# A change to a kernel

A Trainium2 kernel in Tile. Each change is traced through the code before it is run; then its result is given, and at the end why.

## The inputs

From the reference program:

~~~python
D_MODEL = 1024
BATCH = 1
SEQ = 512
DEPTH = 2
BLOCK = 128
HEAD_DIM = 64
N_BRANCH = 4
BRANCH_WIDTH = 512
EPS = 1e-6
A_HEADS = 8
IDX_HEADS = 8
IDX_DIM = 32
TOPK_MAX = 256
B_GROUPS = ((128, 1), (512, 4), (2048, 16))
B_HEADS = 8
C_HEADS = 8
C_NOPE = 64
C_ROPE = 32
C_V = 64
C_Q_LORA = 256
C_KV_LORA = 128
ROPE_THETA = 10000.0
D_HEADS = 8
D_KV_HEADS = 2
D_WINDOW = 128
NUM_BUCKETS = 32
MAX_DISTANCE = 2048
N_BIAS_HEADS = A_HEADS + len(B_GROUPS) * B_HEADS + D_HEADS
A_SIZES = (A_HEADS * HEAD_DIM, A_HEADS * HEAD_DIM, A_HEADS * HEAD_DIM, BRANCH_WIDTH,
           IDX_HEADS * IDX_DIM, IDX_DIM, IDX_HEADS)
B_SIZES = (len(B_GROUPS) * B_HEADS * HEAD_DIM,) * 3 + (BRANCH_WIDTH,)
C_SIZES = (C_Q_LORA, C_KV_LORA, C_ROPE, BRANCH_WIDTH)
D_SIZES = (D_HEADS * HEAD_DIM, D_KV_HEADS * HEAD_DIM, D_KV_HEADS * HEAD_DIM, BRANCH_WIDTH)
GATE_SIZES = (D_MODEL,) * N_BRANCH
IN_GROUPS = (A_SIZES, B_SIZES, C_SIZES, D_SIZES, GATE_SIZES)
def setup_inputs(seed: int = 0) -> dict:
    key = jax.random.key(seed)
    ks = jax.random.split(key, 16)
    f32 = jnp.float32
    def normal(k, shape, scale):
        return jax.random.normal(k, shape, f32) * scale
    def gain(k, shape):
        return 1.0 + 0.05 * jax.random.normal(k, shape, f32)
    return {
        'x': normal(ks[0], (BATCH, SEQ, D_MODEL), 1.0),
        'norm_gain': gain(ks[1], (DEPTH, D_MODEL)),
        'w_in': normal(ks[2], (DEPTH, D_MODEL, N_IN), D_MODEL ** -0.5),
        'qk_gain_a': gain(ks[3], (DEPTH, 2, HEAD_DIM)),
        'qk_gain_b': gain(ks[4], (DEPTH, 2, HEAD_DIM)),
        'qk_gain_c': gain(ks[5], (DEPTH, 2, C_NOPE + C_ROPE)),
        'qk_gain_d': gain(ks[6], (DEPTH, 2, HEAD_DIM)),
        'c_q_gain': gain(ks[7], (DEPTH, C_Q_LORA)),
        'c_kv_gain': gain(ks[8], (DEPTH, C_KV_LORA)),
        'w_q_b': normal(ks[9], (DEPTH, C_Q_LORA, C_HEADS * (C_NOPE + C_ROPE)), C_Q_LORA ** -0.5),
        'w_kv_b': normal(ks[10], (DEPTH, C_KV_LORA, C_HEADS * (C_NOPE + C_V)), C_KV_LORA ** -0.5),
        'sinks': normal(ks[11], (DEPTH, D_HEADS), 0.5),
        'rel_bias': normal(ks[12], (NUM_BUCKETS, N_BIAS_HEADS), 0.1),
        'w_branch': normal(ks[13], (DEPTH, N_BRANCH, BRANCH_WIDTH, D_MODEL), BRANCH_WIDTH ** -0.5),
        'w_out': normal(ks[14], (DEPTH, D_MODEL, D_MODEL), D_MODEL ** -0.5),
    }
def setup_inputs(seed=0):
    import zlib
    import numpy as np
    out = dict(_drawn_inputs(seed))
    spreads = {}
    factors = {'norm_gain': 2.729,
     'qk_gain_a': 8.0,
     'qk_gain_b': 8.0,
     'qk_gain_c': 8.0,
     'qk_gain_d': 8.0,
     'c_q_gain': 8.0,
     'c_kv_gain': 8.0,
     'sinks': 8.0,
     'rel_bias': 4.858}
    for name, (base, spread) in spreads.items():
        noise = np.random.default_rng([zlib.crc32(name.encode()), seed]).standard_normal(out[name].shape)
        drawn = base * np.exp(spread * noise) if base else spread * noise
        out[name] = jnp.asarray(drawn.astype(out[name].dtype))
    for name, factor in factors.items():
        out[name] = (out[name] * factor).astype(out[name].dtype)
    return out
~~~

## The kernel

This version passes the check below. Parts that the changes do not touch are left out, as marked.

~~~python
import math
from contextlib import ExitStack, nullcontext
import numpy as np
import concourse.bass as bass
import concourse.tile as tile
from concourse import mybir
F32 = mybir.dt.float32
F32R = mybir.dt.float32r
BF = mybir.dt.bfloat16
I32 = mybir.dt.int32
AF = mybir.ActivationFunctionType
OP = mybir.AluOpType
# ... lines 13 to 15 left out
D = 1024
S = 512
KT = D // 128
NT = S // 128
EPS = 1e-6
NEG = -1e30
BIG = 3e38
# ... lines 23 to 29 left out
OFF_G = OFF_D + 1280
Z_OFF = (OFF_A + 1536, OFF_B + 4608, OFF_C + 416, OFF_D + 768)
SEG_A = SEG_C = 0
SEG_D, SEG_G0, SEG_G1, SEG_G2 = 640, 1024, 1408, 1664
SEG_LEN = 1920
SEG_W = {SEG_A: 640, SEG_D: 384, SEG_G0: 384, SEG_G1: 256, SEG_G2: 256}
C_ROW = 40
PK = 160
R_CQ, R_CQS, R_CK, R_CKS = 27, 59, 91, 123
# ... lines 39 to 48 stand in the diff
         "ew": 24, "wd": 24, "wt": 24, "mn": 8, "tot": 8}
FIXED = {"w": 2048, "wr": 1024, "M": 2048, "xn": 8192, "rp": 8, **SMALL}
FIXED_F32 = ("wr", "M", *SMALL)
FIXED_F32R = ("w", "xn", "rp")
def chunk_cols(job):
    kind = job[0]
    r = np.arange
    if kind == "idx":
        return np.concatenate([OFF_A + 2048 + r(296), OFF_C + 384 + r(32)])
    if kind == "cin":
        return OFF_C + r(384)
    if kind == "pair":
        br, p = job[1], job[2]
        if br == BR_A:
# ... lines 63 to 73 left out
    kind = job[0]
    if kind in ("idx", "cin", "pair", "qk2", "d0", "d1"):
# ... lines 76 to 102 left out
def plan():
# ... lines 104 to 106 left out
        for _ in range(min(n, len(merges))):
            m = merges.pop(0)
            w.append(m)
    for i, br in enumerate(ORDER):
# ... lines 111 to 119 left out
        for p in range(4):
            if br == BR_B:
                for g in range(3):
# ... lines 123 to 126 left out
                    fill(next(n))
                w += [("mix", p)]
                continue
            if br == BR_D:
                w += [("z", br, p), ("attD", p)]
            elif br == BR_A:
                w += [("pair", br, p), ("z", br, p), ("attA", p)]
            else:
                if p % 2 == 0:
                    w += [("cq", p // 2)]
                w += [("ckv", p), ("z", br, p), ("attC", p)]
            fill(next(n))
            w += [("y", br, p)]
            if i < 3 and ORDER[i + 1] == BR_C and p == CIN_AT:
                w += [("cin",)]
        if i < 3:
            merges += [("merge", br, j) for j in range(8)]
# ... lines 144 to 153 left out
XLOAD = 2
MASK_POOL = 1
BOTH = (0, 1, 0, 0)
SQ_POOL = 7
NORM_AT = 7
PV64 = 1
D0_AT = 3
GAIN_POOL = 1
CLS_POOL = 0
# ... lines 163 to 168 stand in the diff
    table, off = [], 0
    for job in JOBS:
        for s in job_slots(job):
            n = sum(len(c) for _, _, c in s)
            table.append((job, s, off, n))
            off += n
    return table, off
SLOTS, WTOT = slot_table()
def t5_bucket(d):
    d = np.maximum(d, 0)
    logd = np.log(np.maximum(d, 1).astype(np.float32) / np.float32(16))
    large = 16 + (logd / np.float32(math.log(2048 / 16)) * np.float32(16)).astype(np.int32)
    return np.where(d < 16, d, np.minimum(large, 31))
def bias_onehot():
    oh = np.zeros((33, SEG_LEN), np.float32)
# ... lines 184 to 193 left out
    seg(SEG_G1, 256, 4 * (127 - u), 127 - u >= 0)
    seg(SEG_G2, 256, 4 * (127 - u), (127 - u >= 0) & ((127 - u) % 4 == 0))
    return oh
def rope_tables():
    half = 16
    freq = np.float32(10000.0) ** (-np.arange(half, dtype=np.float32) / np.float32(half))
    ang = np.arange(S, dtype=np.float32)[:, None] * freq[None, :].astype(np.float32)
    c, s = np.cos(ang).astype(np.float32), np.sin(ang).astype(np.float32)
    cos = np.concatenate([c, c], 1).reshape(NT, 128, 32).transpose(1, 0, 2)
# ... lines 203 to 209 stand in the diff
                sel[b + 2 * g + h, g, h * 64:(h + 1) * 64] = 1.0
    return sel
def build(ctx, tc, A, depth=2, dump=None):
    nc = tc.nc
    pe, ve, ac, gp, sy = nc.tensor, nc.vector, nc.scalar, nc.gpsimd, nc.sync
    cp = ctx.enter_context(tc.tile_pool(name="const", bufs=1))
    sp = ctx.enter_context(tc.tile_pool(name="sb", bufs=1))
    pp = ctx.enter_context(tc.tile_pool(name="ps", bufs=1, space=PSUM))
    dp = ctx.enter_context(tc.tile_pool(name="dr", bufs=1, space=DRAM))
# ... lines 219 to 226 left out
    def T(shape, dt, tag, pool=None):
        uid[0] += 1
        if tag in ring:
            slots = ring[tag]
            slots[0] += 1
            v = slots[1][(slots[0] - 1) % BUFS[tag]]
            if len(shape) == 2:
                return v
            names = "abcdefg"[:len(shape) - 1]
            return v.rearrange(f"p ({' '.join(names)}) -> p {' '.join(names)}",
                               **{x: m for x, m in zip(names[1:], shape[2:])})
        return (pool or sp).tile(shape, dt, name=f"{tag}_{uid[0]}", tag=tag, bufs=BUFS[tag])
    def ps_acc():
        return T([128, 512], F32, "acc", pp)
    def ps_s():
        return T([128, 512], F32, "S", pp)
    def ps_t(dt=F32):
        return T([128, 512], dt, "T", pp)
    def ps_o():
        return T([128, 512], F32, "T", pp)
    mm = pe.matmul
    def m_tiles():
        return [T([128, KT // 2, S], F32, "M") for _ in range(2)]
    cbuf = cp.tile([128, 3172 + fixed_size(FIXED_F32)], F32, name="cbuf")
    cbufr = cp.tile([128, 1152 + fixed_size(FIXED_F32R)], F32R, name="cbufr")
    fixed(cbuf, 3172, FIXED_F32)
    fixed(cbufr, 1152, FIXED_F32R)
    xt = m_tiles()
# ... lines 255 to 262 stand in the diff
    ve.memset(mhalf, -0.5)
    ac.activation(mhalf[:, :1], mhalf[:, :1], AF.Copy)
    gdram = dp.tile([C_ROW + 1, SEG_LEN], F32, name="gdram")
    def late_consts():
        with tc.issue_after(wdma[0].ins):
            sy.dma_start(idf, A["ident"])
# ... lines 269 to 275 stand in the diff
        sy.dma_start(rb, A["relb"])
        rhl = T([128, 1024], F32R, "qk")[:33, :2 * (C_ROW + 1)].rearrange("p (e c) -> p e c", e=2)
        ve.tensor_copy(rhl[:, 0], rb)
        ve.tensor_tensor(rhl[:, 1], rb, rhl[:, 0], op=OP.subtract)
        for i in range(4):
            oh = T([128, 512], F32, "tmp")[:33, :480]
            sy.dma_start(oh, A["onehot"][:, i * 480:(i + 1) * 480])
            ohr = T([128, 1024], F32R, "qk")[:33, :480]
            ac.copy(ohr, oh)
            o = ps_t()
            for e in range(2):
                mm(o[:C_ROW + 1, :480], rhl[:, e], ohr, start=e == 0, stop=e == 1)
            gs = T([128, 512], F32, "th")[:C_ROW + 1, :480]
            ve.tensor_copy(gs, o[:C_ROW + 1, :480])
            sy.dma_start(gdram[:, i * 480:(i + 1) * 480], gs)
    def load_bias(row, seg, n):
        b = T([128, 512], F32, "bias")[:, :n]
        g = gdram[row:row + 1, seg:seg + SEG_W[seg]]
        with tc.issue_after(wdma[0].ins):
# ... lines 295 to 297 left out
    def rsqrt(eng, r, ss, n, scale, eps=EPS):
        y = T([128, 8], F32, "nx")[:, :n]
        ins = eng.tensor_scalar(y, ss, scale, eps, op0=OP.mult, op1=OP.add)
        gp.tensor_tensor(r, y, mhalf[:, :n], op=OP.pow)
        return ins
    def layer(l, xt):
# ... lines 304 to 313 left out
        def next_slot(job, pin=lambda ins: ins):
# ... lines 315 to 317 left out
            raw = T([128, 1024], F32, "wr")[:, :n]
            wdma[0] = pin(sy.dma_start(raw, wbase[l, :, off:off + n]))
            hl = T([128, 2, 1024], F32R, "w")
            h, lo = hl[:, 0, :n], hl[:, 1, :n]
            pin(ac.copy(h, raw))
            lcnt[0] += LO_POOL.get(job[0], 0)
            e = ve
            if lcnt[0] >= 1:
                lcnt[0] -= 1
                e = gp
            pin(e.tensor_tensor(lo, raw, h, op=OP.subtract))
# ... lines 329 to 337 stand in the diff
                src = xt[kt // 4][:, kt % 4]
                g = pk[:, kt:kt + 1]
                pin(ac.activation(xg[kt][:, 0], src, AF.Copy, scale=g))
                last[1] = pin(ve.scalar_tensor_tensor(xg[kt][:, 1], src, g, xg[kt][:, 0], op0=OP.mult, op1=OP.subtract))
            def square(kt):
                src = xt[kt // 4][:, kt % 4]
                if kt == 0:
                    pin(ac.activation(sqa, src, AF.Square))
                else:
                    sq = T([128, 512], F32, "sq")
                    last[0] = pin(ac.activation(sq, src, AF.Square))
                    pin((gp if l == 0 and kt < SQ_POOL else ve).tensor_tensor(sqa, sqa, sq, op=OP.add))
            def load(k0, n):
                if l == 0:
                    pin(sy.dma_start(xt[k0 // 4][:, k0 % 4:k0 % 4 + n], A["xT"][:, k0:k0 + n]))
            load(0, 1)
            for i in range(4):
                if l == 0:
# ... lines 356 to 359 left out
                    slots.append(next_slot(("idx",), pin))
# ... lines 361 to 369 left out
            else:
                slots = [next_slot(("idx",)) for _ in range(4)]
            return xg, sqa, slots
        pin = tc.keep_in_program_order if l == 0 else lambda ins: ins
        last = [None, None]
        xg, sqa, idx_slots = gain_parts()
# ... lines 376 to 386 left out
        ve.tensor_tensor(rl, r2, rh, op=OP.subtract)
        dg = T([128, 2, 512], F32R, "dg")
# ... lines 389 to 407 left out
        def t_bank(slots, w, t, x=None):
            x = x or [xhl[:, :, kt] for kt in range(KT)]
            o = ps_acc()
            ts = slice(t * 128, (t + 1) * 128)
            for kt in range(KT):
                h, lo = slots[kt // 2]
                a = (kt % 2) * w
                xs = [x[kt][:, e, ts] for e in range(2)]
                mm(o[:, :w], xs[0], h[:, a:a + w], start=kt == 0, stop=False)
                mm(o[:, :w], xs[0], lo[:, a:a + w], start=False, stop=False)
                mm(o[:, :w], xs[1], h[:, a:a + w], start=False, stop=kt == KT - 1)
            return o
        def t_banks(slots, w, x):
            os = [ps_acc() for _ in range(NT)]
            for kt in range(KT):
                h, lo = slots[kt // 2]
                a = (kt % 2) * w
                for t, o in enumerate(os):
                    ts = slice(t * 128, (t + 1) * 128)
                    with tc.issue_after(norm_mm.ins) if kt >= NORM_AT else nullcontext():
                        mm(o[:, :w], x[kt][:, 0, ts], h[:, a:a + w], start=kt == 0, stop=False)
                        mm(o[:, :w], x[kt][:, 0, ts], lo[:, a:a + w], start=False, stop=False)
                        mm(o[:, :w], x[kt][:, 1, ts], h[:, a:a + w], start=False, stop=kt == KT - 1)
            return os
        def f_bank(parts, mh, ml, w=S):
            o = ps_acc()
            n = len(parts)
            for kt, (h, lo) in enumerate(parts):
                mm(o[:, :w], h, mh[kt], start=kt == 0, stop=False)
                mm(o[:, :w], h, ml[kt], start=False, stop=False)
                mm(o[:, :w], lo, mh[kt], start=False, stop=kt == n - 1)
            return o
        xhs = [xh[:, kt] for kt in range(KT)]
        xls = [xl[:, kt] for kt in range(KT)]
        def split_ps(hi, lo, src, scale=None):
            if scale is None:
                ac.copy(hi, src)
                ve.tensor_tensor(lo, src, hi, op=OP.subtract)
            else:
                ac.activation(hi, src, AF.Copy, scale=scale)
                ve.scalar_tensor_tensor(lo, src, scale, hi, op0=OP.mult, op1=OP.subtract)
        def u4():
# ... lines 450 to 457 stand in the diff
            env["d0"] = []
            for i in range(4):
                with ExitStack() as es:
                    if l == 0:
                        for j in last if i >= D0_AT else last[:2]:
                            es.enter_context(tc.issue_after(j.ins))
                    env["d0"].append(next_slot(("d0",)))
            for t in range(NT):
                o = evac(banks[t], 328, r2[:, t:t + 1])
                gp.tensor_copy(iw[:, t], o[:, 288:296])
                gp.tensor_copy(cpe[:, t], o[:, 296:328])
                kb = o[:, None, 256:288].to_broadcast([128, 2, 32])
                ac.copy(ikx[:, t, 0], kb)
                ve.tensor_tensor(ikx[:, t, 1], kb, ikx[:, t, 0], op=OP.subtract)
                if t == 0:
                    continue
                iqxx = T([128, 8, 2, 2, 32], F32R, "qk")
                for hh in range(2):
                    iqx = iqxx[:, 4 * hh:4 * hh + 4]
                    qb = o[:, hh * 128:hh * 128 + 128].rearrange("p (h d) -> p h d", h=4)
                    qb = qb[:, :, None, :].to_broadcast([128, 4, 2, 32])
                    ac.copy(iqx[:, :, :, 0, :], qb)
                    ve.tensor_tensor(iqx[:, :, :, 1, :], qb, iqx[:, :, :, 0, :], op=OP.subtract)
                    p = ps_t(F32R)
                    for h in range(4):
                        pe.transpose(p[:, h * 128:(h + 1) * 128], iqx[:, h], idr)
# ... lines 484 to 491 stand in the diff
            p = ps_t(F32R)
            for t in range(NT):
                pe.transpose(p[:, t * 128:(t + 1) * 128], ikx[:, t], idr)
            ac.copy(ikT, p)
            sc = [cbuf[:, a:a + n] for a, n in ((1440, 256), (1696, 384), (2080, 512))]
            for qb in range(1, NT):
                n = (qb + 1) * 128
                s0 = sc[qb - 1][:, :n]
                for h in range(8):
                    p = ps_s()
                    mm(p[:, :n], iqT[h][:, qb * 128:(qb + 1) * 128], ikT[:, :n], start=True, stop=True)
                    rl = T([128, 512], F32, "P")
                    ac.activation(rl[:, :n], p[:, :n], AF.Relu)
                    if h == 0:
                        ve.tensor_scalar(s0, rl[:, :n], iw[:, qb, 0:1], None, op0=OP.mult)
                    else:
                        ve.scalar_tensor_tensor(s0, rl[:, :n], iw[:, qb, h:h + 1], s0, op0=OP.mult, op1=OP.add)
                gp.affine_select(s0[:, n - 128:], s0[:, n - 128:], pattern=[[-1, 128]], compare_op=OP.is_ge, fill=NEG,
                                 base=0, channel_multiplier=1)
            return sc
        def topk_rounds(sc, notsel):
            for qb in range(1, NT):
                n = (qb + 1) * 128
                wk = sc[qb - 1][:, :n]
                for i in range(TOPK // 8):
                    mx = T([128, 8], F32, "mx")
                    ve.max(mx, wk)
                    ve.match_replace(wk, mx, wk, -BIG)
                    if i == TOPK // 8 - 1:
                        ve.tensor_scalar(notsel[qb - 1][:, :n], wk, -BIG, NEG, op0=OP.not_equal, op1=OP.mult)
                    yield
        def topk_after(ins, n=1):
            with tc.issue_after(ins.ins):
                for _ in range(n):
                    next(env["topk"], None)
        def evac(o, n, scale=1.0):
            raw = T([128, 512], F32, "raw")[:, :n]
# ... lines 529 to 533 left out
        def norm_heads(o, n, scale=1.0):
            o = evac(o, n * 64, scale)
            sq = T([128, 512], F32, "ssq")[:, :n * 64]
# ... lines 537 to 541 left out
            qn = T([128, 512], F32, "qh")[:, :n * 64].rearrange("p (h d) -> p h d", h=n)
            ins = ve.tensor_tensor(qn, o.rearrange("p (h d) -> p h d", h=n), r[:, :, None].to_broadcast([128, n, 64]),
                                   op=OP.mult)
            return qn, ins
        def heads_out(dst, qns, h0, gain=None, perm=False):
# ... lines 547 to 567 left out
        def do_pair(job):
            br = job[1]
# ... lines 570 to 574 left out
            for t in range(NT):
# ... lines 576 to 578 left out
                qn, last = norm_heads(o, 4)
# ... lines 580 to 586 left out
        def do_qk2(job):
            slots = [next_slot(job) for _ in range(4)]
            qns = []
            for t in range(NT):
                qn, last = norm_heads(t_bank(slots, 512, t), 8)
# ... lines 592 to 594 left out
        def do_dilated(job, qns):
# ... lines 596 to 610 left out
            pv = p.rearrange("p (t h d) -> p t h d", t=NT, h=2)
            split_ps(vv[:, :, :, 0:64], vv[:, :, :, 64:128], pv)
            return uq, ks, vv
        def do_d():
# ... lines 615 to 619 left out
            for t in range(NT):
                o = t_bank(slots, 384, t, x=xg)
                r = r2[:, t:t + 1]
                qn, last = norm_heads(o, 4, r)
# ... lines 624 to 636 left out
        def do_cin():
            slots = [next_slot(("cin",)) for _ in range(4)]
            cx = [T([128, 8 * 128], F32, "PT").rearrange("p (t d) -> p t d", t=NT), T([128, 1024], F32, "qk")[:, :NT * 128].rearrange("p (t d) -> p t d", t=NT)]
            for t in range(NT):
                o = evac(t_bank(slots, 384, t), 384)
                sq = T([128, 512], F32, "ssq")[:, :384]
# ... lines 643 to 652 left out
            cT = [[x[:, e] for x in cTt] for e in range(2)]
# ... lines 654 to 682 left out
        def do_cq(p, cT):
            h, lo = next_slot(("cq", p))
            qcs = []
            for t in range(NT):
# ... lines 687 to 689 left out
                ts = slice(t * 128, (t + 1) * 128)
# ... lines 691 to 697 left out
                sq = T([128, 512], F32, "ssq")[:, :384]
# ... lines 699 to 710 left out
        def do_cpair(p, cT, qcs):
# ... lines 712 to 714 left out
            for t in range(NT):
                if t % 2 == 0:
                    kc = T([128, 512], F32, "kc").rearrange("p (t h d) -> p t h d", t=2, h=2)[..., :96]
                ts = slice(t * 128, (t + 1) * 128)
                o = ps_acc()
                mm(o[:, :256], cT[0][2][:, ts], h[:, :256], start=True, stop=False)
                mm(o[:, :256], cT[0][2][:, ts], lo[:, :256], start=False, stop=False)
                mm(o[:, :256], cT[1][2][:, ts], h[:, :256], start=False, stop=True)
                split_ps(vv[:, t, :, 0:64], vv[:, t, :, 64:128], o[:, 128:256].rearrange("p (h d) -> p h d", h=2))
                o = evac(o, 128)
                sq = T([128, 512], F32, "ssq")[:, :128]
                ac.activation(sq, o, AF.Square)
                ss = T([128, 8], F32, "nss")[:, :2]
                ve.tensor_reduce(ss, sq.rearrange("p (h d) -> p h d", h=2), axis=AX.X, op=OP.add)
                gp.tensor_tensor(ss, ss, kpe[:, t, 32:33].to_broadcast([128, 2]), op=OP.add)
                r = T([128, 8], F32, "nr")[:, :2]
                rsqrt(gp, r, ss, 2, 1.0 / 96)
                ve.tensor_tensor(kc[:, t % 2, :, 0:64], o.rearrange("p (h d) -> p h d", h=2),
                                 r[:, :, None].to_broadcast([128, 2, 64]), op=OP.mult)
                gp.tensor_tensor(kc[:, t % 2, :, 64:96], kpe[:, t, None, 0:32].to_broadcast([128, 2, 32]),
                                 r[:, :, None].to_broadcast([128, 2, 32]), op=OP.mult)
                if t % 2 == 0:
                    continue
                hf = t // 2
                cs = slice(hf * 256, hf * 256 + 256)
                for u, x, i0, g in ((uq, qcs[hf], 2 * (p % 2), None), (uk, kc, 0, par[:96, 3:4])):
                    pt = ps_t()
                    for i in range(2):
                        for j in range(2):
                            pe.transpose(pt[:96, (2 * i + j) * 128:(2 * i + j + 1) * 128], x[:, j, i0 + i], idf)
                    for i in range(2):
                        split_ps(u[i][:96, 0, cs], u[i][:96, 1, cs], pt[:96, i * 256:(i + 1) * 256], g)
            return uq, uk, vv
        STEPS = {
            "full": [[(0, 0, 0, 1), (128, 1, 0, 2)], [(0, 2, 0, 3)], [(0, 3, 0, 4)]],
            "band": [[(0, 0, 0, 1), (128, 1, 0, 2)], [(0, 2, 1, 2), (256, 3, 2, 2)]],
            "class": [[(0, 0, 0, 1), (128, 1, 1, 1), (256, 2, 2, 1), (384, 3, 3, 1)]],
        }
        def scores(kind, step, qk, bias, nm, den, mask, sink, both):
            s = ps_s()
            o = 0
# ... lines 756 to 773 stand in the diff
                sa, sb = src[qb]
                if kind == "full":
                    bs = bias[:, 512 - n:512]
                    if mask is not None and qb > 0:
                        bm = T([128, 512], F32, "bm")[:, :n]
                        (gp if MASK_POOL else ve).tensor_tensor(bm, bs, mask(qb, n), op=OP.add)
                        bs = bm
                else:
                    bs = bias[:, 256 - n:256]
                if sb is not None:
                    bm = T([128, 512], F32, "bm")[:, :n]
                    ve.tensor_tensor(bm, sb, bs, op=OP.add)
                    bs = bm
                ve.tensor_tensor_reduce(p[:, off:off + n], sa, bs, op0=OP.add, op1=OP.min,
                                        scale=-1.0, scalar=BIG if sink is None else sink[1],
                                        accum_out=nm[:, qb:qb + 1])
                ac.activation(p[:, off:off + n], p[:, off:off + n], AF.Exp, bias=nm[:, qb:qb + 1], scale=-1.0,
                              accum_out=den[:, qb:qb + 1])
            return p
        def norm_p(step, p, nm, den, sink):
            q0, q1 = step[0][1], step[-1][1] + 1
            if sink is not None:
                es = T([128, 4], F32, "es")
                ac.activation(es[:, q0:q1], nm[:, q0:q1], AF.Exp, bias=sink[0], scale=1.0)
                ve.tensor_tensor(den[:, q0:q1], den[:, q0:q1], es[:, q0:q1], op=OP.add)
            rd = T([128, 4], F32, "rd")
            ve.reciprocal(rd[:, q0:q1], den[:, q0:q1])
# ... lines 801 to 848 stand in the diff
                            q0 = (2 * hf + e) * 128
                            n = (2 - e) * 128
                            ops = [(0, 128, ph), (0, 128, pl)]
# ... lines 852 to 879 stand in the diff
                return ac.copy(nat_view(dst[a:a + 64], perm), perm_view(o[:64], perm))
            tmp = T([128, 512], F32, "tmp")
            ac.copy(tmp[a:a + 64], o[b:b + 64])
            return ve.tensor_tensor(dst[a:a + 64], o[a:a + 64], tmp[a:a + 64], op=OP.add)
        def do_z(n, p):
            h, lo = next_slot(("z", n, p))
            o = f_bank([(h[:, k * 128:(k + 1) * 128], lo[:, k * 128:(k + 1) * 128]) for k in range(KT)], xhs, xls)
            th = T([128, 512], F32, "th")
            ac.activation(th, o, AF.Tanh, scale=0.5)
            sz = T([128, 512], F32, "sz")
            ve.scalar_tensor_tensor(sz, th, 1.0, o, op0=OP.add, op1=OP.mult)
            return sz
        def y_out(y):
            yy = T([128, 2, 512], F32R, "y")
            ac.copy(yy[:, 0], y)
# ... lines 895 to 897 left out
        def do_merge(n, ft, ys):
            slots = [next_slot(("merge", n, ft)) for _ in range(2)]
# ... lines 900 to 903 left out
            th = T([128, 512], F32, "th")
            ac.activation(th, g, AF.Tanh, scale=0.5)
            o = f_bank([part(8 + j) for j in range(4)], [y[0] for y in ys], [y[1] for y in ys])
            if ft // 4 not in merged:
                merged[ft // 4] = T([128, KT // 2, S], F32, "M")
            m = merged[ft // 4][:, ft % 4]
            if ft not in started:
                started.add(ft)
                ve.scalar_tensor_tensor(m, th, 1.0, o, op0=OP.add, op1=OP.mult)
            else:
                tm = T([128, 512], F32, "tmp")
                ve.scalar_tensor_tensor(tm, th, 1.0, o, op0=OP.add, op1=OP.mult)
                ve.tensor_tensor(m, m, tm, op=OP.add)
        def head_stack(uq, ks, h, hk=None):
            k = ks[h if hk is None else hk]
            def f(qb, k0, n):
                q = uq[:, h, qb * 128:(qb + 1) * 128]
                return [(q, k[:, e, k0:k0 + n]) for e in range(2)]
            def both(qb):
                return [(uq[:, h, qb * 128:(qb + 1) * 128], k[:, :, qb * 128:(qb + 1) * 128])]
# ... lines 924 to 934 stand in the diff
            nm, den = nat[:, :, :, 0, :], nat[:, :, :, 1, :]
            mn = T([128, NT, 2], F32, "mn")
            ve.tensor_tensor(mn, nm[:, 0], nm[:, 1], op=OP.min)
            ve.tensor_tensor(mn, mn, nm[:, 2], op=OP.min)
            ew = T([128, 3, NT, 2], F32, "ew")
            for g in range(3):
                ve.tensor_tensor(ew[:, g], mn, nm[:, g], op=OP.subtract)
            ac.activation(ew, ew, AF.Exp)
            wd = T([128, 3, NT, 2], F32, "wd")
            for g in range(3):
                ve.tensor_tensor(wd[:, g], ew[:, g], den[:, g], op=OP.mult)
            tot = T([128, NT, 2], F32, "tot")
            ve.tensor_tensor(tot, wd[:, 0], wd[:, 1], op=OP.add)
            ve.tensor_tensor(tot, tot, wd[:, 2], op=OP.add)
# ... lines 949 to 952 left out
            pt = ps_s()
            for t in range(NT):
                pe.transpose(pt[:6, t * 128:(t + 1) * 128], wt[:, t].rearrange("p g h -> p (g h)"), idf)
            ac.copy(wrow[0:6], pt[:6])
            ve.tensor_tensor(wrow[32:38], pt[:6], wrow[0:6], op=OP.subtract)
            s = T([128, 512], F32, "s")
            for g in range(3):
                o = ps_s()
                mm(o, sel[:, g], wrow, start=True, stop=True)
                if g == 0:
                    ve.tensor_tensor(s, o, sg[0], op=OP.mult)
                else:
                    ve.tensor_tensor(sg[g], o, sg[g], op=OP.mult)
                    ve.tensor_tensor(s, s, sg[g], op=OP.add)
            return s
        ys = [[None] * 4 for _ in range(4)]
# ... lines 969 to 971 left out
        for w in PLAN:
# ... lines 973 to 990 left out
            elif kind == "attB":
                p, g = w[1:]
                uq, ks, vv = env["pair"]
                if g == 0:
                    stt_ = T([128, 3, NT, 2, 2], F32, "st")
                    nat = T([128, 3, NT, 2, 2], F32, "nat")
                    env["nat", p], env["sg", p] = nat, [T([128, 512], F32, "G") for _ in range(3)]
                dst = stt_ if g else nat
# ... lines 999 to 1002 left out
                if g:
                    sd = T([128, 16], F32, "sd", dp)
                    sy.dma_start(sd, stt_[:, g].rearrange("p t a h -> p (t a h)"))
                    sv = sd.rearrange("p (t e) -> (p t) e", e=4).rearrange("(t j) e -> j t e", j=128)
# ... lines 1007 to 1012 left out
            elif kind == "cin":
                cT = do_cin()
# ... lines 1015 to 1018 left out
            elif kind == "attC":
# ... lines 1020 to 1022 left out
                def qk_c(h):
                    def f(qb, k0, n):
                        q = [uq[h][:96, e, qb * 128:(qb + 1) * 128] for e in range(2)]
                        k = [uk[h][:96, e, k0:k0 + n] for e in range(2)]
                        return [(q[0], k[0]), (q[0], k[1]), (q[1], k[0])]
                    def both(qb):
                        ts = slice(qb * 128, (qb + 1) * 128)
                        return [(uq[h][:96, 0, ts], uk[h][:96, :, ts]), (uq[h][:96, 1, ts], uk[h][:96, 0, ts])]
# ... lines 1031 to 1035 left out
            elif kind == "attA":
# ... lines 1037 to 1039 left out
                att_pair(BR_A, "full", p, lambda h: head_stack(uq, ks, h), lambda h: lambda kb: vv[:, kb, h],
                         lambda h: load_bias(2 * p + h, SEG_A, 512), True, False, s, st("nm"), st("den"),
                         mask=lambda h: lambda qb, n: notsel[qb - 1][:, :n])
# ... lines 1043 to 1045 left out
            elif kind == "attD":
# ... lines 1047 to 1049 left out
                last = att_pair(BR_D, "band", p, lambda h: head_stack(uqs[p], ks, h, p // 2), lambda h: lambda kb: vv[:, kb, p // 2],
                         lambda h: load_bias(32 + 2 * p + h, SEG_D, 256), True, False, s, st("nm"), st("den"),
                         sink=lambda h: (pk[:, 19 + 2 * p + h:20 + 2 * p + h], nsink[:, 2 * p + h:2 * p + h + 1]))
# ... lines 1053 to 1069 left out
            elif kind == "out":
                ft = w[1]
                h, lo = next_slot(w)
                xr = T([128, 512], F32, "xr")
# ... lines 1074 to 1078 left out
                xn = T([128, 512], F32, "tmp") if xnew is None else xnew[ft // 4][:, ft % 4]
# ... lines 1080 to 1083 left out
    for l in range(1, depth):
        xsrc.append(dp.tile([128, KT, S], F32, name=f"x{l}"))
    for l in range(depth):
        xt = layer(l, xt)
def host_arrays(inp, depth=2):
# ... lines 1089 to 1092 left out
    for l in range(depth):
        src = {"w_in": g["w_in"][l], "w_q_b": g["w_q_b"][l], "w_kv_b": g["w_kv_b"][l], "w_out": g["w_out"][l]}
# ... lines 1095 to 1106 left out
        for i, nm in enumerate(("qk_gain_a", "qk_gain_b", "qk_gain_d")):
# ... lines 1108 to 1139 left out
~~~

## The check

Each version is built for the chip and then run in the instruction-level simulator with its race detector on. The run must end, and the outputs must be finite and agree with the reference within bounds. A version can fail by a data race, a semaphore race, a deadlock, NaN or inf, wrong values, a read of memory that it has not written, or a refusal by the build. The simulator fills memory that was never written with NaN and refuses most reads of bytes that still belong to an earlier tile. Tile gives a tile its slot at its first write; tiles of one tag take their slots in the order in which the code first writes them, while other ready work may be reordered; a deadlock over slots is found when the kernel is built. The race detector takes semaphore waits and drains, with what follows from them, as order. Queue order serves between TensorE's matmuls and transposes, except in the row-tile case below; on another engine it does not order a compute instruction's write after an earlier compute instruction's read, whatever the distance. It also counts as data races, when nothing orders them, two engines on one PSUM bank and 32-partition quadrant, reads included; two matmuls from different row tiles of one tiling mode into one bank and quadrant; and two Pool instructions in which different Q7 cores both read or both write the same 16 partitions, the cores being counted from each operand's start partition. A wait on an engine's compute instruction covers its earlier compute instructions. Most reads of SBUF or PSUM bytes last written under another tensor's name are refused, padding included.

## Change 1, to the kernel above

~~~diff
--- before.py
+++ after.py
@@ -39,10 +39,10 @@
 BR_A, BR_B, BR_C, BR_D = range(4)
 BUFS = {
     "acc": 4, "S": 3, "T": 5,
-    "M": 2, "xn": 1, "U4": 8, "y": 4, "G": 6, "cT": 4, "wr": 3, "w": 6, "PT": 2, "P": 5, "bias": 3,
-    "s": 3, "tmp": 2, "th": 3, "sz": 3, "ssq": 2, "qn": 2, "qh": 6, "qk": 3, "nx": 6, "nss": 3, "nr": 5,
-    "ikT": 1, "iq": 1, "raw": 4, "sq": 2, "dg": 1, "rp": 2, "xr": 3, "mx": 4,
-    "nm": 5, "den": 5, "es": 2, "rd": 3, "st": 1, "nat": 3, "sd": 4,
+    "M": 2, "xn": 1, "U4": 8, "y": 4, "G": 6, "cT": 4, "wr": 3, "w": 6, "PT": 4, "P": 5, "bias": 3,
+    "s": 3, "tmp": 2, "th": 3, "sz": 3, "ssq": 2, "qn": 2, "qh": 6, "qk": 3, "nx": 8, "nss": 4, "nr": 8,
+    "ikT": 1, "iq": 2, "raw": 4, "sq": 2, "dg": 1, "rp": 2, "xr": 3, "mx": 4,
+    "nm": 8, "den": 8, "es": 4, "rd": 6, "st": 1, "nat": 3, "sd": 4,
     "cq": 2, "kc": 2, "bm": 5, "mn": 2, "ew": 2, "wd": 2, "tot": 2, "wt": 2,
 }
 SMALL = {"nx": 8, "nss": 8, "nr": 8, "mx": 8, "nm": 4, "den": 4, "es": 4, "rd": 4, "st": 48, "nat": 48,
@@ -163,6 +163,7 @@
 TOPK_D = 0
 TOPK_ATTD = 0
 TOPK_B = (1, 1, 1, 1)
+AHEAD = 2
 PLAN = plan()
 JOBS = [w for w in PLAN if w[0] in ("idx", "pair", "qk2", "v", "z", "merge", "out", "cin", "cq", "ckv", "d0", "d1")]
 def slot_table():
@@ -203,7 +204,7 @@
     sin = np.concatenate([-s, s], 1).reshape(NT, 128, 32).transpose(1, 0, 2)
     return np.ascontiguousarray(np.stack([cos, sin], 1))
 def selectors():
-    sel = np.zeros((38, 3, 128), np.float32)
+    sel = np.zeros((128, 3, 128), np.float32)
     for b in (0, 32):
         for g in range(3):
             for h in range(2):
@@ -255,8 +256,8 @@
     idf, ones, mhalf = cbuf[:, 0:128], cbuf[:, 128:256], cbuf[:, 256:264]
     rope = cbuf[:, 264:520].rearrange("p (i t d) -> p i t d", i=2, t=NT)
     onesr = cbufr[:, 1024:1152]
-    idr, wrow = cbufr[:, 0:128], cbufr[:38, 128:640]
-    sel = cbufr[:38, 640:1024].rearrange("p (g c) -> p g c", g=3)
+    idr, wrow = cbufr[:, 0:128], cbufr[:, 128:640]
+    sel = cbufr[:, 640:1024].rearrange("p (g c) -> p g c", g=3)
     ve.memset(ones, 1.0)
     ve.tensor_copy(onesr, ones)
     ve.memset(wrow.bitcast(F32), 0.0)
@@ -269,7 +270,7 @@
         ve.tensor_copy(idr, idf)
     def later_consts():
         sy.dma_start(rope, A["rope"])
-        sf = T([128, 512], F32, "ssq")[:, :384][:38].rearrange("p (g c) -> p g c", g=3)
+        sf = T([128, 512], F32, "ssq")[:, :384].rearrange("p (g c) -> p g c", g=3)
         sy.dma_start(sf, A["sel"])
         ve.tensor_copy(sel, sf)
         rb = T([128, 512], F32, "qn")[:, :256][:33, :C_ROW + 1]
@@ -329,9 +330,7 @@
             return h, lo
         def gain_parts():
             xg = [T([128, 2, 512], F32R, "y") for _ in range(4)]
-            for i in range(2):
-                b = T([128, 2, 1024], F32R, "PT")
-                xg += [b[:, :, j * 512:(j + 1) * 512] for j in range(2)]
+            xg += [T([128, 2, 512], F32R, "PT") for _ in range(4)]
             sqa = T([128, 512], F32, "s")
             slots = []
             def parts(kt):
@@ -450,8 +449,8 @@
             return T([128, 2, 512], F32R, "U4")
         env = {}
         def do_idx():
-            iqx_ = T([128, KT // 2, S], F32R, "iq")
-            iqT = [T([128, 512], F32R, "G") for _ in range(4)] + [iqx_[:, h] for h in range(4)]
+            iqx_ = [T([128, 2, S], F32R, "iq") for _ in range(2)]
+            iqT = [T([128, 512], F32R, "G") for _ in range(4)] + [iqx_[h // 2][:, h % 2] for h in range(4)]
             ikT = T([128, 512], F32R, "ikT")
             ikx = T([128, 2 * NT, 2, 2, 32], F32R, "qk")[:, :NT]
             banks = t_banks(idx_slots, 328, xg)
@@ -484,8 +483,8 @@
                     ts = slice(t * 128, (t + 1) * 128)
                     pv = p.rearrange("p (h q) -> p h q", h=4)
                     if hh:
-                        ac.copy(iqx_[:, 0:2, ts], pv[:, 0:2])
-                        ve.tensor_copy(iqx_[:, 2:4, ts], pv[:, 2:4])
+                        ac.copy(iqx_[0][:, :, ts], pv[:, 0:2])
+                        ve.tensor_copy(iqx_[1][:, :, ts], pv[:, 2:4])
                     else:
                         for h in range(4):
                             (ac.copy if h < 2 else ve.tensor_copy)(iqT[h][:, ts], pv[:, h])
@@ -756,18 +755,14 @@
             src = {}
             for off, qb, k0, nk in step:
                 n = nk * 128
-                if nk == 1 and both:
-                    ops = qk.both(qb)
-                    for i, (a, b) in enumerate(ops):
-                        mm(s[:, o:o + (256 if i == 0 else 128)], a, b, start=i == 0, stop=i == len(ops) - 1)
-                    src[qb] = s[:, o:o + 128], s[:, o + 128:o + 256]
-                    o += 256
-                else:
-                    ops = qk(qb, k0 * 128, n)
-                    for i, (a, b) in enumerate(ops):
-                        mm(s[:, o:o + n], a, b, start=i == 0, stop=i == len(ops) - 1)
-                    src[qb] = s[:, o:o + n], None
-                    o += n
+                one = nk == 1 and both
+                ops = qk.both(qb) if one else qk(qb, k0 * 128, n)
+                for i, (a, b) in enumerate(ops):
+                    w = n if not one else 256 if i == 0 else 128
+                    yield
+                    env["mm"] = mm(s[:, o:o + w], a, b, start=i == 0, stop=i == len(ops) - 1)
+                src[qb] = (s[:, o:o + 128], s[:, o + 128:o + 256]) if one else (s[:, o:o + n], None)
+                o += 256 if one else n
             p = T([128, 512], F32, "P")
             for off, qb, k0, nk in step:
                 n = nk * 128
@@ -801,48 +796,70 @@
             for off, qb, k0, nk in step:
                 gp.tensor_scalar(p[:, off:off + nk * 128], p[:, off:off + nk * 128], rd[:, qb:qb + 1], 0.0,
                                  op0=OP.mult, op1=OP.add)
-        def attend(kind, qk, v, bias, nm, den, norm, both, mask=None, sink=None):
-            o = ph = pl = None
-            for step in STEPS[kind]:
-                if kind == "class":
-                    p = T([128, 512], F32, "P")
-                    for i in range(2):
-                        s = ps_s()
-                        for j in range(2):
-                            mm(s[:, j * 256:(j + 1) * 256], *qk.both(2 * i + j)[0], start=True, stop=True)
-                        sv = s.rearrange("p (j e k) -> p j e k", j=2, e=2)
-                        sb = T([128, 512], F32, "bm")[:, :256].rearrange("p (j k) -> p j k", j=2)
-                        (gp if CLS_POOL else ve).tensor_tensor(sb, sv[:, :, 1], bias[:, None, 0:128].to_broadcast([128, 2, 128]),
-                                         op=OP.add)
-                        for j in range(2):
-                            qb = 2 * i + j
-                            pv = p[:, qb * 128:(qb + 1) * 128]
-                            ve.tensor_tensor_reduce(pv, sv[:, j, 0], sb[:, j], op0=OP.add, op1=OP.min, scale=-1.0,
-                                                    scalar=BIG, accum_out=nm[:, qb:qb + 1])
-                            ac.activation(pv, pv, AF.Exp, bias=nm[:, qb:qb + 1], scale=-1.0,
-                                          accum_out=den[:, qb:qb + 1])
+        def class_scores(qk, bias, nm, den):
+            p = T([128, 512], F32, "P")
+            for i in range(2):
+                s = ps_s()
+                for j in range(2):
+                    yield
+                    env["mm"] = mm(s[:, j * 256:(j + 1) * 256], *qk.both(2 * i + j)[0], start=True, stop=True)
+                sv = s.rearrange("p (j e k) -> p j e k", j=2, e=2)
+                sb = T([128, 512], F32, "bm")[:, :256].rearrange("p (j k) -> p j k", j=2)
+                (gp if CLS_POOL else ve).tensor_tensor(sb, sv[:, :, 1], bias[:, None, 0:128].to_broadcast([128, 2, 128]),
+                                                       op=OP.add)
+                for j in range(2):
+                    qb = 2 * i + j
+                    pv = p[:, qb * 128:(qb + 1) * 128]
+                    ve.tensor_tensor_reduce(pv, sv[:, j, 0], sb[:, j], op0=OP.add, op1=OP.min, scale=-1.0,
+                                            scalar=BIG, accum_out=nm[:, qb:qb + 1])
+                    ac.activation(pv, pv, AF.Exp, bias=nm[:, qb:qb + 1], scale=-1.0,
+                                  accum_out=den[:, qb:qb + 1])
+            return p
+        class Head:
+            def __init__(self, kind, qk, v, bias, nm, den, norm, both, mask=None, sink=None):
+                self.kind, self.qk, self.v, self.bias, self.nm, self.den = kind, qk, v, bias, nm, den
+                self.norm, self.both, self.mask, self.sink = norm, both, mask, sink
+                self.o = self.ph = self.pl = None
+                self.p = {}
+            def scores(self, step):
+                if self.kind == "class":
+                    p = yield from class_scores(self.qk, self.bias, self.nm, self.den)
                 else:
-                    p = scores(kind, step, qk, bias, nm, den, mask, sink, both)
-                if norm:
-                    norm_p(step, p, nm, den, sink)
+                    p = yield from scores(self.kind, step, self.qk, self.bias, self.nm, self.den, self.mask, self.sink,
+                                          self.both)
+                if self.norm:
+                    norm_p(step, p, self.nm, self.den, self.sink)
+                self.p[step[0]] = p
+            def turn(self, step, between):
+                kind, p = self.kind, self.p.pop(step[0])
                 if kind != "full" and step is STEPS[kind][0] or kind == "full" and step[-1][1] in (1, 2):
                     nb = {"band": 8, "class": 4, "full": 4 * step[-1][1]}[kind]
-                    phl = T([128, 2, nb * 128], F32R, "PT")
-                    ph, pl = phl[:, 0], phl[:, 1]
+                    self.ph, self.pl = [T([128, nb * 128], F32R, "PT") for _ in range(2)]
                 pt = ps_t()
                 blocks = [(qb, k0 + j) for off, qb, k0, nk in step for j in range(nk)]
+                behind = None
                 for i in range(len(blocks)):
-                    pe.transpose(pt[:, i * 128:(i + 1) * 128], p[:, i * 128:(i + 1) * 128], idf)
+                    with tc.issue_after(behind.ins) if behind is not None else nullcontext():
+                        t = pe.transpose(pt[:, i * 128:(i + 1) * 128], p[:, i * 128:(i + 1) * 128], idf)
+                    if i < len(blocks) - 1:
+                        behind = between(t)
                 if kind == "full":
                     i = 0
                     for off, qb, k0, nk in step:
                         src = pt[:, i * 128:(i + nk) * 128].rearrange("p (k q) -> p k q", k=nk)
-                        hh = ph.rearrange("p (k e q) -> p k e q", e=2, q=128)[:, :nk, qb % 2]
-                        ll = pl.rearrange("p (k e q) -> p k e q", e=2, q=128)[:, :nk, qb % 2]
+                        hh = self.ph.rearrange("p (k e q) -> p k e q", e=2, q=128)[:, :nk, qb % 2]
+                        ll = self.pl.rearrange("p (k e q) -> p k e q", e=2, q=128)[:, :nk, qb % 2]
                         split_ps(hh, ll, src)
                         i += nk
+                else:
+                    b0 = 0 if step[0][1] == 0 else 3
+                    n = len(blocks) * 128
+                    split_ps(self.ph[:, b0 * 128:b0 * 128 + n], self.pl[:, b0 * 128:b0 * 128 + n], pt[:, :n])
+            def values(self, step):
+                kind, v, ph, pl = self.kind, self.v, self.ph, self.pl
+                if kind == "full":
                     if step[-1][1] % 2:
-                        o = o or ps_o()
+                        o = self.o = self.o or ps_o()
                         hf = step[-1][1] // 2
                         for kb in range(2 * hf + 2):
                             e = int(kb == 2 * hf + 1)
@@ -852,28 +869,28 @@
                             if e and PV64:
                                 ops = [(0, 64, ph), (0, 64, pl), (64, 128, ph)]
                             for i, (a, b, x) in enumerate(ops):
-                                mm(o[:b - a, q0:q0 + n], v(kb)[:, a:b], x[:, (2 * kb + e) * 128:(2 * kb + 2) * 128],
-                                   start=kb == 0 and i == 0, stop=bool(e) and i == len(ops) - 1, skip_group_check=True)
-                else:
-                    b0 = 0 if step[0][1] == 0 else 3
-                    n = len(blocks) * 128
-                    split_ps(ph[:, b0 * 128:b0 * 128 + n], pl[:, b0 * 128:b0 * 128 + n], pt[:, :n])
-            if kind != "full":
-                o = ps_o()
-                for kb in range(NT):
-                    if kind == "class":
-                        c = slice(kb * 128, kb * 128 + 128)
-                        for i, (a, x) in enumerate(((0, ph), (0, pl), (64, ph))):
-                            mm(o[:64, c], v(kb)[:, a:a + 64], x[:, c], start=i == 0, stop=i == 2)
-                        continue
-                    b0, n = 2 * kb, (2 if kb < 3 else 1) * 128
-                    ops = [(0, 128, ph), (0, 128, pl)]
-                    if kb == 3 and PV64:
-                        ops = [(0, 64, ph), (0, 64, pl), (64, 128, ph)]
-                    for i, (a, b, x) in enumerate(ops):
-                        mm(o[:b - a, kb * 128:kb * 128 + n], v(kb)[:, a:b], x[:, b0 * 128:b0 * 128 + n],
-                           start=kb == 0 and i == 0, stop=kb == NT - 1 and i == len(ops) - 1, skip_group_check=True)
-            return o
+                                yield
+                                env["mm"] = mm(o[:b - a, q0:q0 + n], v(kb)[:, a:b], x[:, (2 * kb + e) * 128:(2 * kb + 2) * 128],
+                                               start=kb == 0 and i == 0, stop=bool(e) and i == len(ops) - 1,
+                                               skip_group_check=True)
+                elif step is STEPS[kind][-1]:
+                    o = self.o = ps_o()
+                    for kb in range(NT):
+                        if kind == "class":
+                            c = slice(kb * 128, kb * 128 + 128)
+                            for i, (a, x) in enumerate(((0, ph), (0, pl), (64, ph))):
+                                yield
+                                env["mm"] = mm(o[:64, c], v(kb)[:, a:a + 64], x[:, c], start=i == 0, stop=i == 2)
+                            continue
+                        b0, n = 2 * kb, (2 if kb < 3 else 1) * 128
+                        ops = [(0, 128, ph), (0, 128, pl)]
+                        if kb == 3 and PV64:
+                            ops = [(0, 64, ph), (0, 64, pl), (64, 128, ph)]
+                        for i, (a, b, x) in enumerate(ops):
+                            yield
+                            env["mm"] = mm(o[:b - a, kb * 128:kb * 128 + n], v(kb)[:, a:b], x[:, b0 * 128:b0 * 128 + n],
+                                           start=kb == 0 and i == 0, stop=kb == NT - 1 and i == len(ops) - 1,
+                                           skip_group_check=True)
         def o_sum(dst, o, h, perm):
             a, b = (0, 64) if h == 0 else (64, 0)
             if perm:
@@ -924,11 +941,46 @@
             f.both = both
             return f
         def att_pair(br, kind, p, qk, v, bias, norm, perm, dst, nm, den, **kw):
-            for h in range(2):
-                extra = {k: f(h) for k, f in kw.items()}
-                o = attend(kind, qk(h), v(h), bias(h), nm(h), den(h), norm, BOTH[br], **extra)
-                last = o_sum(dst, o, h, perm)
-            return last
+            heads = {}
+            units = [(h, step) for h in range(2) for step in STEPS[kind]]
+            last = [None]
+            def scores_of(i):
+                h, step = units[i]
+                if h not in heads:
+                    heads[h] = Head(kind, qk(h), v(h), bias(h), nm(h), den(h), norm, BOTH[br],
+                                    **{k: f(h) for k, f in kw.items()})
+                yield from heads[h].scores(step)
+            def values_of(i):
+                h, step = units[i]
+                yield from heads[h].values(step)
+                if step is STEPS[kind][-1]:
+                    last[0] = o_sum(dst, heads[h].o, h, perm)
+            def step_on(work):
+                while work:
+                    env["mm"] = None
+                    try:
+                        next(work[0])
+                    except StopIteration:
+                        work.pop(0)
+                    if env["mm"] is not None:
+                        return env["mm"]
+            work = []
+            for i in range(min(AHEAD, len(units))):
+                for _ in scores_of(i):
+                    pass
+            for i, (h, step) in enumerate(units):
+                if i + AHEAD < len(units):
+                    work.append(scores_of(i + AHEAD))
+                def between(t):
+                    with tc.issue_after(t.ins):
+                        return step_on(work)
+                heads[h].turn(step, between)
+                while work:
+                    step_on(work)
+                work.append(values_of(i))
+            while work:
+                step_on(work)
+            return last[0]
         def st(tag):
             return lambda h: T([128, NT], F32, tag)
         def mix(p, nat, sg):
~~~

### Trace

1. The hunks, in the order of the diff.
 - `BUFS`: "PT" 2→4, "iq" 1→2, "nx" 6→8, "nss" 3→4, "nr" 5→8, "nm"/"den" 5→8, "es" 2→4, "rd" 3→6.
 - `AHEAD = 2` is new.
 - `selectors`: 38→128 rows.
 - `wrow`, `sel`: views of `cbufr` on 128 partitions, not 38.
 - `later_consts`: `sf` on 128 partitions.
 - `gain_parts`: four "PT" tiles [128, 2, 512] replace two tiles cut in halves.
 - `do_idx`: `iqx_` becomes two "iq" tiles, with matching evacuation lines.
 - `scores`: becomes a generator; PSUM tag "S".
 - `attend`: replaced by `class_scores` and `Head` with `scores`, `turn` and `values`; tags "P", "S", "bm", "PT", "T".
 - `att_pair`: units (head, step), generators stepped between transposes.

2. Space. "PT" was 2 × 2·1024·4 = 16384 bytes a partition. Now its largest tile is [128, 1024] or [128, 2, 512], 4096 bytes, times 4 = 16384. "iq" was 8192 and is 2 × 4096. The small rings add 2·8 + 8 + 3·8 + 3·4 + 3·4 + 2·4 + 3·4 = 92 floats, 368 bytes. `cbuf` is sized by `fixed_size(FIXED_F32)`. Growth is small, so the version likely still fits.

3. Are rows 38 to 127 of `wrow` and `sel` written before `mm(o, sel[:, g], wrow, ...)`? `ve.memset(wrow.bitcast(F32), 0.0)` covers the widened view, and `ve.tensor_copy(sel, sf)` covers 128 rows, loaded from `A["sel"]`, whose host array is now `np.zeros((128, 3, 128))`. The mix writes rows 0:6 and 32:38 only, so the rest adds 0·0. Values are unchanged. The declaration of `A["sel"]` is not printed.

4. Do the new "iq" indices match? `iqT[4+h]` is `iqx_[h // 2][:, h % 2]`; `ac.copy(iqx_[0][:, :, ts], pv[:, 0:2])` fills h = 0, 1 and the VectorE copy into `iqx_[1]` fills 2, 3. Both match. Each tile gets writes for all four t only if t = 0 is skipped: `if t == 0: continue` leaves columns 0:128 unwritten, and `do_idx` reads `iqT[h][:, qb * 128:...]` for qb from 1. Closed.

5. Does `gain_parts` change contents? Users take `xg[kt][:, 0]` and `xg[kt][:, 1]`, each 512 wide; the four new tiles give that shape directly. Eight entries remain. Closed.

6. `scores`: with `one`, w = 256 for i = 0 and 128 afterwards, o advances 256; otherwise w = n. This equals the removed branches. A `yield` precedes each matmul, and `env["mm"]` is set by it. The result `p` is returned through `yield from`. The first two units are drained by `for _ in scores_of(i): pass`, so `self.p` is filled before `turn` pops it. For i = 2, `work.append(scores_of(2))` occurs in trip 0 and `while work: step_on(work)` drains it before trip 1. Every `p` exists when popped.

7. Can the PE ordering edges form a cycle? `between(t)` issues one matmul under `tc.issue_after(t.ins)`, and the next transpose follows that matmul. Each edge points from an earlier traced TensorE instruction to a later one. The edge goes only on the engine of `t`, so VectorE or ScalarE work in the resumed generator is free. A `None` from `step_on` falls to `nullcontext()`. No backward edge from these.

8. Slots of the look-ahead. "P": at most the current unit and two ahead, 3 of 5. "S": 3, each consumed by the unit's own VectorE work. "nm"/"den": two heads of four floats each in a ring of 8. "bias": two heads, 3 slots. No shortage shown.

9. Now the generators in `att_pair` for kind "full" (branch A here; the printed `qk_c` with its three-operand list points to C as well, its call is not printed). Units: 0 = (0, step0), 1 = (0, step1), 2 = (0, step2), 3 to 5 for head 1. Trip 0: work = [scores_of(2)]; `turn(step0)`: `step[-1][1]` = 1, so `self.ph, self.pl` become tiles a, b of 4·128 = 512 columns. Two of three blocks' gaps step the score work; `split_ps` writes a, b. The work drains. Then `work.append(values_of(0))`, which only creates the generator; none of its body has run.

10. Trip 1: `work.append(scores_of(3))` gives [values_of(0), scores_of(3)]. `turn(step1)`: step1 is `[(0, 2, 0, 3)]`, `step[-1][1]` = 2, in (1, 2), so `self.ph, self.pl` are rebound to new tiles c, d of 1024 columns before any transpose. Blocks are (2,0), (2,1), (2,2), so `between` runs after the first.

11. Which tiles does the value work of step0 take? `step_on` calls `next(work[0])`, which starts `values_of(0)`, and only then runs `kind, v, ph, pl = self.kind, self.v, self.ph, self.pl`. Both units are head 0, the same `Head` object, so ph, pl are c, d. `step[-1][1] % 2` is 1 for step0, so the body goes on: hf = 0, kb = 0, e = 0, `mm(o[:128, 0:256], v(0)[:, 0:128], x[:, 0:256], ...)` with x = c. The first writes of c and d are the `split_ps(hh, ll, src)` at the end of `turn(step1)`, after this matmul in the code.

12. Could some other line have written c or d earlier? They were created a few lines above by `T([128, nb * 128], F32R, "PT")`; "PT" is not in `FIXED`, so they are pool tiles rather than ring views of already written storage, and no write is traced in between. Could the scheduler place the split first? A later write after an earlier read is held back by the tracked dependency, and that split needs all three transposes, the second of which is behind this very matmul by `tc.issue_after(behind.ins)`. The read is therefore ahead of the write on every schedule. The slot of "PT" either holds nothing under this name or holds an earlier tile's bytes, such as an `xg` part.

13. A small correction to step 9: step0 has blocks (0,0), (1,0), (1,1), three blocks, so two gaps. The finding does not move.

14. Other kinds. "band" and "class" allocate only at `STEPS[kind][0]` and their matmuls belong to the last step. Values of head 0's last step run during `turn` of head 1, another object, so the late capture is harmless there. For "full", step2 does not allocate, and its values also run under head 1's turn. Only step0 of each "full" head is hit, in both heads.

15. Weighing. Spaces, widened constants and score order hold. The certain fault is the late binding of `self.ph`/`self.pl`: the first value matmuls of each "full" head read tiles that have not been written. If a run got past it, the weights would be wrong as well, but the unwritten read comes first. A builder that stumbles on a tile without a slot would be another face of the same fault; the forecast is a read of never-written or foreign memory.

Verdict before the run: it reads memory that it has not written, or goes out of bounds (chance of passing: 3 in 100).

### Result

The version read memory that it had not written, or went out of bounds.

~~~text
RuntimeError: Attempt to read data for sbuf tensor PT_517_2035 (id: 237) accessed memory that's potentially conflicting with
  - PT_404_1679 (line 239, 
~~~

## Trying a fix

Step 11 found this. PT_517_2035 is the unwritten tile being read; the earlier tile PT_404_1679, to which line 239 belongs before the message is cut, still owns those bytes. Each step's `ph`, `pl` must be kept from its turn until its values run.

~~~diff
--- before.py
+++ after.py
@@ -822,4 +822,5 @@
                 self.o = self.ph = self.pl = None
                 self.p = {}
+                self.hl = {}
             def scores(self, step):
                 if self.kind == "class":
@@ -836,4 +837,5 @@
                     nb = {"band": 8, "class": 4, "full": 4 * step[-1][1]}[kind]
                     self.ph, self.pl = [T([128, nb * 128], F32R, "PT") for _ in range(2)]
+                self.hl[step[0]] = self.ph, self.pl
                 pt = ps_t()
                 blocks = [(qb, k0 + j) for off, qb, k0, nk in step for j in range(nk)]
@@ -857,5 +859,6 @@
                     split_ps(self.ph[:, b0 * 128:b0 * 128 + n], self.pl[:, b0 * 128:b0 * 128 + n], pt[:, :n])
             def values(self, step):
-                kind, v, ph, pl = self.kind, self.v, self.ph, self.pl
+                kind, v = self.kind, self.v
+                ph, pl = self.hl.pop(step[0])
                 if kind == "full":
                     if step[-1][1] % 2:
~~~

The values of `step0` now read the pair that its own turn wrote, while `turn` of `step1` fills another pair. Two pairs of "PT" fit the four slots, and the next head's first pair is first written after the reads of the `step0` pair are traced. No space is added. The keys `step[0]` differ within each kind. A slot or ordering fault in the look-ahead could still have been hidden, but the counts of "S" and "P" show none. Chance of passing: 86 in 100.

The patched version passed the check.

The run confirms that keeping each step's pair until its values run is enough for the check; the patched version was not run on a chip. The patch cures the fault: the value matmuls of `step0` now read the tiles that their own turn wrote. It adds no ordering edge and gives up neither the look-ahead nor the interleaving. The pair could also be passed as arguments at `work.append(values_of(i))`.

## Why change 1 failed

The rule is in the check's text: most reads of bytes that still belong to an earlier tile are refused.

The former `attend` made its value matmuls right after `split_ps` and before the next rebinding of `ph, pl`, so they always read the pair just written.

A chip has no such refusal. By the code it would multiply stale bytes for step0's probabilities, giving wrong attention output (not run).

The trace in hindsight. The forecast was right, and by the real cause. Step 11 decided it, with step 10 for the rebinding and step 12 for the order of read and write.

Step 4 is loose in "gets writes for all four t only if t = 0 is skipped": with `if t == 0: continue` the tiles are written for three values of t, 1 to 3. Its conclusion stands, since `qb` starts at 1.

The counts that carry weight hold: 16384 bytes for "PT" before and after, 92 floats or 368 bytes of small rings, three blocks and two gaps, 512 and 1024 columns.

Step 9 left open that kind C is "full", its call being left out; `attA` alone carries the finding. Step 3 rested on an unprinted declaration of `A["sel"]`; the patched version keeps the widened constants and passed. That pass also bears out step 8, which found no shortage of slots for the look-ahead.

To carry over. When straight-line code becomes generators that are resumed later, an attribute read in the body is read only when a `next` reaches its line, never at creation. Check for each whether another call can rebind it before that `next`; arguments passed at creation keep their binding.
